# A change to a kernel

A Trainium2 kernel in raw Bass. Each change is traced through the code before it is run; then its result is given, and at the end why.

## The inputs

From the reference program:

~~~python
D_MODEL = 1024
BATCH = 1
SEQ = 256
DEPTH = 2
RMS_EPS = 1e-5
SSD_EXPAND = 2
SSD_INNER = SSD_EXPAND * D_MODEL
SSD_HEAD_DIM = 64
SSD_HEADS = SSD_INNER // SSD_HEAD_DIM
SSD_STATE = 128
SSD_GROUPS = 4
SSD_HPG = SSD_HEADS // SSD_GROUPS
SSD_CONV = 4
SSD_CHUNK = 128
SSD_CONV_CH = SSD_INNER + 2 * SSD_GROUPS * SSD_STATE
ATTN_HEAD_DIM = 128
ATTN_KV_HEADS = D_MODEL // ATTN_HEAD_DIM
ATTN_PATTERNS = ((128, 1), (512, 4), (2048, 16))
ATTN_N_PAT = len(ATTN_PATTERNS)
ATTN_Q_HEADS = ATTN_N_PAT * ATTN_KV_HEADS
ATTN_OUT = ATTN_KV_HEADS * ATTN_HEAD_DIM
ATTN_BLOCK = 128
ROPE_THETA = 500000.0
ROPE_DIM = ATTN_HEAD_DIM // 4
FFN_HIDDEN = -(-8 * D_MODEL // (3 * 256)) * 256
_SEGMENTS = (SSD_INNER, SSD_CONV_CH, SSD_HEADS, ATTN_Q_HEADS * ATTN_HEAD_DIM,
             ATTN_OUT, ATTN_OUT, D_MODEL, D_MODEL)
IN_SPLITS = tuple(int(s) for s in np.cumsum(_SEGMENTS)[:-1])
N_IN = int(sum(_SEGMENTS))
PLE_DIM = 256
MIX_WIDTH = D_MODEL
RET_HEAD_DIM = 128
def setup_inputs(seed=0):
    out = dict(first_inputs(seed))
    for name, value in second_inputs(seed + 1).items():
        if name != "x":
            out[name + "_2"] = value
    return out
def setup_inputs(seed=0):
    import zlib
    import numpy as np
    out = dict(_drawn_inputs(seed))
    spreads = {}
    factors = {'d_skip': 4.931,
     'ssd_norm': 2.779,
     'ret_norm_g_2': 5.82,
     'q_norm_g_2': 8.0,
     'k_norm_g_2': 8.0,
     'ple_norm_g_2': 4.488,
     'rel_bias_2': 6.977}
    for name, (base, spread) in spreads.items():
        noise = np.random.default_rng([zlib.crc32(name.encode()), seed]).standard_normal(out[name].shape)
        drawn = base * np.exp(spread * noise) if base else spread * noise
        out[name] = __import__('jax').numpy.asarray(drawn.astype(out[name].dtype))
    for name, factor in factors.items():
        out[name] = (out[name] * factor).astype(out[name].dtype)
    return out
~~~

## The kernel

This version passes the check below. Parts that the changes do not touch are left out, as marked.

~~~python
from contextlib import ExitStack
import numpy as np
import concourse.bass as bass
from concourse import mybir
F32 = mybir.dt.float32
F32R = mybir.dt.float32r
U16 = mybir.dt.uint16
ALU = mybir.AluOpType
ACT = mybir.ActivationFunctionType
AX = mybir.AxisListType
P = 128
D = 1024
KD = D // P
S = 256
T = S // P
L = 2
INNER, GROUPS, STATE = 2048, 4, 128
HEADS = 32
HPG = HEADS // GROUPS
HD = INNER // HEADS
TAPS = 4
FFN = 2816
KF = FFN // P
EPS1, EPS2 = 1e-5, 1e-6
NEG = -1e30
SCALE = float(P) ** -0.5
PATTERNS = ((128, 1), (512, 4), (2048, 16))
NPAT = len(PATTERNS)
BUCKETS, MAX_DIST = 32, 2048
REV = S + P
RING = 3
CH = 2048
W_COLS = 512
# ... lines 34 to 37 left out
DT_AT = 5120
NT1 = len(TILES1)
SSD_AT = 2 * NT1
ATT_AT = SSD_AT + INNER // 256
OUT_AT = ATT_AT + D // 256
GU_AT = OUT_AT + D // 256
NGU = FFN // 256
DOWN_AT = GU_AT + 2 * NGU
SINGLES = 4
DOWN_FULL = (KF - SINGLES) // 2
# ... lines 48 to 50 left out
FULL_AT = DOWN_AT + SINGLES
PAIRED1 = (OUT_AT - 1, GU_AT - 1, CHUNKS1 - 1)
QUARTERS = ((0, 0), (1, 0), (0, 1), (1, 1))
ACT_TILE = [sum(name[0] not in "xBC" for name in TILES1[:i + 1]) for i in range(NT1)]
VEC_TILE = [sum(name[0] in "xBC" for name in TILES1[:i + 1]) for i in range(NT1)]
# ... lines 56 to 58 left out
PLE_AT = 12
OUT2_AT = 2 * NT2 + 1
GATE_AT = OUT2_AT + D // 256
# ... lines 62 to 64 left out
C_MIX, C_FFN, C_CW, C_CB, C_SN = 0, 8, 16, 112, 136
C_DTB, C_AL, C_DS, C_WDT = 152, 184, 216, 248
N_PAR1 = C_WDT + KD * HEADS
C_NG, C_YW, C_QN, C_KN, C_FG, C_PT = 0, 8, 16, 17, 18, 26
N_PAR2 = C_PT + 2 * S
N_PAR = max(N_PAR1, N_PAR2)
K_ID, K_GAIN, K_TRI, K_LATER, K_STEPS, K_MASK = 0, 136, 144, 272, 400, 528
K_ROPE1 = K_MASK + NPAT * S
K_KDEC = K_ROPE1 + 2 * T * 32
K_HEAD = K_KDEC + 4
N_CONST1 = K_HEAD + HEADS
K_ROPE2 = 0
K_DECAY = K_ROPE2 + 2 * T * P
K_QPOW = K_DECAY + 4 * P
N_CONST2 = K_QPOW + 4 * P
VCH1, SCH1 = 70, 4
def tile_chunk(i):
    return 2 * i + (2 * i >= PLE_AT)
class Chain:
    def __init__(self, sem):
        self.sem, self.base, self.n = sem, 0, 0
    def start(self, base):
        self.base, self.n = base, 0
    def then(self, eng, ins):
        ins.then_inc(self.sem, 1)
        self.n += 1
        eng.wait_ge(self.sem, self.base + self.n)
class Signal:
    def __init__(self, sem, per):
        self.sem, self.per = sem, per
    def at(self, layer, n):
        return layer * self.per + n
def bc(ap, *shape):
    return ap.to_broadcast([P, *shape])
def build(nc, stream, pars, const1, const2, onehot, relb, final_g, ple_g, w_x, out, rev):
    ctx = ExitStack()
    with ctx:
        def sb(name, shape, dt=F32):
            return ctx.enter_context(nc.sbuf_tensor(name, shape, dt))
        def sem(name):
            return ctx.enter_context(nc.semaphore(name))
        W = sb("w_raw", [P, RING, CH])
        WH = sb("w_high", [P, RING, CH], F32R)
        WL = sb("w_low", [P, RING, CH], F32R)
# ... lines 109 to 125 left out
        X = sb("scratch", [P, 16384])
        ps = ctx.enter_context(nc.psum_tensor("ps", [P, 8, 512], F32))
# ... lines 128 to 136 left out
        at = [0]
        def cut(n, start=None):
            if start is None:
                start, at[0] = at[0], at[0] + n
            return X[:, start:start + n]
        def early(name, part, tile, n, dt=F32):
            at_byte = b_at + (part * 24 + tile) * S * 4
            return nc.alloc_sbuf_tensor_at(name, [P, n], dt, offset=at_byte)
# ... lines 145 to 148 left out
        EM = [early(f"ssd_decay{i}", 1, 16 + 4 * i, HPG * P)[:, :].rearrange("p (e l) -> p e l", e=HPG)
              for i in range(2)]
        DR = [early(f"decay_rows{t}", 1, 8 + 4 * t, HPG * P, F32R) for t in range(T)]
        def words(name, at_col, shape):
            return nc.alloc_sbuf_tensor_at(name, [P, *shape], U16, offset=x_at + at_col * 4)
        BC0 = cut(2048)
        BC = BC0.rearrange("p (j s) -> p j s", j=8)
        gate_s = BC0.rearrange("p (t n) -> p t n", t=T)
        Y0 = cut(2048)
        Y = [Y0[:, i * 1024:(i + 1) * 1024].rearrange("p (t n) -> p t n", t=T) for i in range(2)]
        gate_a = Y0.rearrange("p (t n) -> p t n", t=T)
        BTOK_AT = at[0]
# ... lines 161 to 164 left out
        Q_AT = at[0]
# ... lines 166 to 169 left out
        ac_words = [Q0[:, 1024 + i * 512:1536 + i * 512].bitcast(U16).rearrange("p (n h) -> p n h", h=2) for i in range(2)]
        act_half = [words(f"act_halves{i}", i * 512, [1024]) for i in range(2)]
        act_turn = [words(f"act_turned_halves{i}", 1024 + i * 512, [8, P]) for i in range(2)]
        actT = Q0[:, 2048:3072].rearrange("p (i n) -> p i n", i=2)
        actT_words = [Q0[:, 2048 + i * 512:2560 + i * 512].bitcast(U16).rearrange("p (n h) -> p n h", h=2) for i in range(2)]
        E_AT = at[0]
# ... lines 176 to 203 left out
        at[0] = 0
# ... lines 205 to 220 left out
        MV_AT = at[0]
# ... lines 222 to 225 left out
        ST_AT = at[0]
        sT = cut(1024).rearrange("p (t h n) -> p t h n", t=T, h=4)
        V2 = cut(2048)
        ev2 = [V2[:, i * 1024:(i + 1) * 1024].rearrange("p (t n) -> p t n", t=T) for i in range(2)]
# ... lines 230 to 233 left out
        ret_half = [words(f"ret_halves{n}", (ST_AT, MV_AT)[n], [2 * T * 512])[:, :] for n in range(2)]
# ... lines 235 to 247 left out
        def tiny(n):
            sat[0] += n
            return small[:, sat[0] - n:sat[0]]
# ... lines 251 to 285 left out
        def signal(name, per):
            return Signal(sem(name), per)
# ... lines 288 to 290 left out
        step_ps = signal("step_ps", 5)
        bc_ps = signal("bc_ps", 2)
        xt_ps = signal("xt_ps", GROUPS)
        row_ps = signal("row_ps", 2 * GROUPS)
        state_ps = signal("state_ps", GROUPS)
        yd_ps = signal("yd_ps", 2 * GROUPS)
        off_ps = signal("off_ps", GROUPS)
        yt_ps = signal("yt_ps", 2 * GROUPS)
        qk_ps = signal("qk_ps", 1)
        qk_split = signal("qk_split", 7)
        qk_turned = [signal("qk_turned0", 16 * 4), signal("qk_turned1", 16 * 3)]
        score_ps = signal("score_ps", 8)
        pt_ps = signal("pt_ps", 8)
        o_ps = signal("o_ps", 8)
        act_split = signal("act_split", NGU)
        act_turned = signal("act_turned", 16 * NGU)
        t0_done = signal("t0_done", 1)
        att_done = signal("att_done", 3)
        out_done = signal("out_done", 3)
        down_done = signal("down_done", 3)
        tile_out = signal("tile_out", ACT_TILE[-1])
        start_high = signal("start_high", 4)
        merged_high = signal("merged_high", 4)
        ffn_high = signal("ffn_high", 4)
        start_squared = signal("start_squared", 1)
        ffn_squared = signal("ffn_squared", 1)
        start_root = signal("start_root", 1)
        ffn_root = signal("ffn_root", 1)
        rinv_out = signal("rinv_out", 1)
        conv_first = signal("conv_first", 6)
        conv_act = signal("conv_act", 6)
# ... lines 322 to 336 left out
        act_whole = signal("act_whole", NGU)
# ... lines 338 to 369 left out
        act_rows = signal("act_rows", NGU)
# ... lines 371 to 375 left out
        ret_split = signal("ret_split", 2)
# ... lines 377 to 401 left out
        rotated = signal("rotated", 2)
# ... lines 403 to 428 left out
        XT = (2, 5, 8, 11)
        ZT = (6, 9, 12, 14)
        QK = (("k0", 3, 1, 15), ("q0", 7, 1, 21), ("q2", 10, 1, 27), ("q4", 13, 1, 33),
              ("k1", 17, 1, 44), ("q1", 19, 0, 46), ("q3", 20, 2, 46), ("q5", 21, 1, 47))
        QK_SPLIT = (12, 20, 26, 32, 42, 44, 46)
        QK_MERGE = (14, 24, 30, 34, 46, 47, 48)
        QK_LAST = 47
        CONV_AT = 4
        HEAD_AT = (36, 38, 40, 42, 48, 50, 52, 54)
        assert [TILES1.index(q[0]) for q in QK] == [q[1] for q in QK]
        assert all(TILES1[i] == f"x{g}" for g, i in enumerate(XT)) and all(TILES1[i] == f"z{g}" for g, i in enumerate(ZT))
        RET_SPLIT, RET_MERGE = (6, 8), (9, 11)
        def tok(t):
            return slice(t * P, (t + 1) * P)
        def four(ap):
            return ap.rearrange("p (j n) -> p j n", j=4)
        def words_of(ap):
            return ap.rearrange("p t n -> p (t n)").bitcast(U16).rearrange("p (n h) -> p n h", h=2)
        def half_of(i):
            return slice(i * 512, (i + 1) * 512)
        def part_of(w, c, i):
            return w[:, c, i * CH // 2:(i + 1) * CH // 2]
        @block.sync
        def _(sp):
            def load_h(q):
                t, i = QUARTERS[q]
                sp.dma_start(h[:, t, half_of(i)], w_x[t * P:(t + 1) * P, half_of(i)]).then_inc(h_loaded[q], 16)
            def load_rows(l, g, t):
                if g == 0:
                    sp.wait_ge(rows_masked.sem, rows_masked.at(l, 1))
                    sp.wait_ge(cumt_out.sem, cumt_out.at(l, 1))
                else:
                    sp.wait_ge(row_ps.sem, row_ps.at(l, 2 * (g - 1) + t + 1))
                n = t * 2 * HEADS + g * 2 * HPG
                sp.dma_start(DR[t][0:2, :].bitcast(F32), cumT[n:n + 2 * HPG, :].bitcast(F32)).then_inc(rows_loaded[t].sem, 16)
            def turn_qk(l, c):
                for n, at_c in enumerate(QK_SPLIT):
                    if c == at_c + 3:
                        sp.wait_ge(qk_split.sem, qk_split.at(l, n + 1))
                        sp.dma_start_transpose(qk_turn[n].rearrange("p (m r) -> p m r", r=P), qk_half[n])\
                            .then_inc(qk_turned[n % 2].sem, 16)
            def load(idx, slot, block, off, n):
                sp.wait_ge(split_done, idx + 1)
                sp.dma_start(W[:, slot, 0:n], stream[bass.ds(block * P, P), off:off + n]).then_inc(w_loaded[slot], 16)
            def load_half(c, i, loaded):
                sp.dma_start(part_of(W, c, i), stream[c * P:(c + 1) * P, i * CH // 2:(i + 1) * CH // 2]).then_inc(loaded, 16)
            load_h(0)
            load_h(1)
# ... lines 477 to 481 left out
            load_half(1, 1, w_loaded[1])
            sp.dma_start(par[:, :], pars[0:P, :]).then_inc(par_loaded, 16)
            for l in range(L):
                for c in range(1, 70):
# ... lines 486 to 488 left out
                    if l == 0 and c == 2:
                        sp.dma_start(con[:, K_TRI:N_CONST1], const1[:, K_TRI:N_CONST1]).then_inc(masks_loaded, 16)
                    for g, i in enumerate(XT):
                        for t in range(T):
                            if c == (13 if g == 0 else 2 * i + 6 + 2 * t):
                                load_rows(l, g, t)
                sp.wait_ge(ffn_weighted.sem, ffn_weighted.at(l, 4))
                sp.dma_start(par[:, :], pars[bass.ds((l + 1) * P, P), :]).then_inc(par_loaded, 16)
                for c in range(70, CHUNKS1 + 1):
                    k = c - DOWN_AT
                    if c < DOWN_AT:
                        load(l * CHUNKS1 + c, c % RING, l * BLOCKS1 + c, 0, CH)
                    elif c < FULL_AT:
                        load(l * CHUNKS1 + c, c % RING, l * BLOCKS1 + DOWN_AT + k // 2, k % 2 * D, D)
                    else:
                        load(l * CHUNKS1 + c, c % RING, l * BLOCKS1 + c - SINGLES // 2, 0, CH)
                    for j in range(NGU):
                        if c == GU_AT + 2 * j + 8:
                            sp.wait_ge(act_split.sem, act_split.at(l, j + 1))
                            sp.dma_start_transpose(act_turn[j % 2][:, :, :], act_half[j % 2][:, :]).then_inc(act_turned.sem, 16)
            sp.wait_ge(merged_rows.sem, merged_rows.at(L - 1, 4))
            sp.dma_start(M0, final_g).then_inc(final_loaded, 16)
            sp.dma_start(c2, const2).then_inc(tables_loaded, 16)
            sp.dma_start(rev_in[:, 0:REV], onehot).then_inc(rev_loaded, 16)
            sp.dma_start(rev_in[:, REV:REV + 4], relb).then_inc(rev_loaded, 16)
            for l in range(L):
                for c in range(l == 0, CHUNKS2):
                    k = l * CHUNKS2 + c
                    load(BASE2 + k, k % RING, L * BLOCKS1 + k, 0, CH)
                    for n in range(2):
                        if c == RET_SPLIT[n] + 3:
                            sp.wait_ge(ret_split.sem, ret_split.at(l, n + 1))
                            sp.dma_start_transpose(ret_back[n].rearrange("p (m r) -> p m r", r=P), ret_half[n])\
                                .then_inc(ret_turned[n].sem, 16)
                    if l + 1 < L and c == GATE_AT + 2:
                        sp.wait_ge(ret_weighted.sem, ret_weighted.at(l, T))
                        sp.dma_start(par[:, :], pars[bass.ds((l + L + 1) * P, P), :]).then_inc(par_loaded, 16)
            for q, (t, i) in enumerate(QUARTERS):
                sp.wait_ge(out_ready, q + 1)
                sp.dma_start(out[t * P:(t + 1) * P, half_of(i)], h[:, t, half_of(i)]).then_inc(stored, 16)
            sp.wait_ge(par_loaded, 2 * L * 16)
            sp.wait_ge(stored, 4 * 16)
        @block.tensor
        def _(pe):
            def products(o, hi, lo, whi, wlo, start, stop, **kw):
                nc.tensor.matmul(o, hi, whi, start=start, stop=False, **kw)
                nc.tensor.matmul(o, hi, wlo, start=False, stop=False, **kw)
                return nc.tensor.matmul(o, lo, whi, start=False, stop=stop, **kw)
            def turn(o, i):
                return nc.tensor.transpose(o, i, ident)
            pe.wait_ge(late_loaded, 16)
            def start_turn(l, q):
                t, i = QUARTERS[q]
                if l:
                    pe.wait_ge(start_h.sem, start_h.at(l - 1, q + 1))
                else:
                    pe.wait_ge(h_loaded[q], 16)
                if q >= 2:
                    pe.wait_ge(start_weighted.sem, start_weighted.at(l, q - 1))
                for j in range(4):
                    last = turn(ps[:, 4 + q % 2, tok(j)], h[:, t, tok(4 * i + j)])
                last.then_inc(start_cols.sem, 1)
            def merged_turn(l, q):
                t, i = QUARTERS[q]
                pe.wait_ge(merged_rows.sem, merged_rows.at(l, q + 1))
                for j in range(4):
                    last = turn(ps[:, 4 + q, tok(j)], rows[:, t, tok(4 * i + j)])
                last.then_inc(merged_cols.sem, 1)
            def ffn_turn(l, q):
                t, i = QUARTERS[q]
                pe.wait_ge(ffn_h.sem, ffn_h.at(l, q + 1))
                pe.wait_ge(merged_ready.sem, merged_ready.at(l, q + 1))
                for j in range(4):
                    last = turn(ps[:, 4 + q, tok(j)], h[:, t, tok(4 * i + j)])
                last.then_inc(ffn_cols.sem, 1)
# ... lines 564 to 737 left out
            def tiles_of(c):
                if c < ATT_AT:
                    return 2 * (c - SSD_AT), 2 * (c - SSD_AT) + 1
                if c < OUT_AT:
                    return 16 + 2 * (c - ATT_AT), 17 + 2 * (c - ATT_AT)
                if c < GU_AT:
                    return 2 * (c - OUT_AT), 2 * (c - OUT_AT) + 1
                if c < FULL_AT:
                    return (c - DOWN_AT,)
                return SINGLES + 2 * (c - FULL_AT), SINGLES + 2 * (c - FULL_AT) + 1
            def chunk(l, c):
# ... lines 749 to 796 left out
                    def wait_for(t, ks):
                        if ks[0] == 0:
                            pe.wait_ge(tile_out.sem, tile_out.at(l, ACT_TILE[-1] - 1 + t))
                        pe.wait_ge(y_ready.sem, y_ready.at(l, 2 * (ks[0] // 4) + t + 1))
                    by_rows(parts, (0, 1, 2, 3), bH, bL, 0, 15, wait_for, t0_done=t0_done)
                elif c < OUT_AT:
                    def wait_for(t, ks):
                        if ks[0] == 16:
                            pe.wait_ge(ssd_gated.sem, ssd_gated.at(l, t + 1))
                        pe.wait_ge(o_ready.sem, o_ready.at(l, ks[1] - 15))
# ... lines 807 to 811 left out
                    def wait_for(t, ks):
                        pe.wait_ge(merged_ready.sem, merged_ready.at(l, 2 * (ks[0] // 4) + t + 1))
# ... lines 814 to 818 left out
                elif c < DOWN_AT:
                    j, half = (c - GU_AT) // 2, (c - GU_AT) % 2
                    b = 2 * (j % 2)
                    if j >= 2 and half == 0:
                        pe.wait_ge(act_rows.sem, act_rows.at(l, j - 1))
                    for t in range(T):
                        if c in (GU_AT, GU_AT + 1):
# ... lines 826 to 833 left out
                else:
                    def wait_for(t, ks):
                        if c == DOWN_AT and t == 1:
                            pe.wait_ge(act_rows.sem, act_rows.at(l, NGU - 1))
                        pe.wait_ge(act_ready.sem, act_ready.at(l, ks[-1] // 2 + 1))
                    if c in PAIRED1:
# ... lines 840 to 850 left out
            def heads_to_cols(o, src):
                for hh in range(4):
                    for t in range(T):
                        last = turn(ps[:, o + hh // 2, (hh % 2) * S + t * P:(hh % 2) * S + (t + 1) * P], src[:, t, tok(hh)])
                return last
            def ret_turn(l):
                pe.wait_ge(mpt_out.sem, mpt_out.at(l, 1))
                for t in range(T):
                    pe.wait_ge(merged_rows.sem, merged_rows.at(L + l, t + 1))
                    for j in range(4):
                        last = turn(ps[:, 4 + t, tok(j)], rows2[:, t, tok(j)])
                    last.then_inc(merged_cols.sem, 1)
            def mem_turn(l):
                for t in range(T):
                    pe.wait_ge(merged_rows.sem, merged_rows.at(L + l, T + t + 1))
                    for j in range(4):
                        last = turn(ps[:, 4 + t, tok(j)], rows2[:, t, tok(4 + j)])
                    last.then_inc(merged_cols.sem, 1)
            def gate_turn(l, q):
                t, i = QUARTERS[q]
                pe.wait_ge(ffn_h.sem, ffn_h.at(L + l, q + 1))
                for j in range(4):
                    last = turn(ps[:, 4 + q, tok(j)], h[:, t, tok(4 * i + j)])
                last.then_inc(ffn_cols.sem, 1)
            def before2(l, c):
# ... lines 876 to 899 left out
                if c == 11:
                    pe.wait_ge(normed.sem, normed.at(l, 1))
                    pe.wait_ge(kv_out.sem, kv_out.at(l, 1))
                    heads_to_cols(4, ev2[1]).then_inc(mo_t_ps.sem, 1)
                if c == 12:
                    pe.wait_ge(normed.sem, normed.at(l, 2))
                    pe.wait_ge(s_decayed.sem, s_decayed.at(l, 1))
                    heads_to_cols(6, ev2[0]).then_inc(mo_t_ps.sem, 1)
                if c == 13:
                    pe.wait_ge(mo_t_out.sem, mo_t_out.at(l, 1))
# ... lines 910 to 980 left out
                    def wait_for(t, ks):
                        if ks[0] == 0:
                            pe.wait_ge(tile2_out.sem, tile2_out.at(l, NT2 - 1 + t))
                        if ks[0] < 4:
                            pe.wait_ge(merged_ready.sem, merged_ready.at(L + l, t + 1))
                        else:
                            pe.wait_ge(merged_ready.sem, merged_ready.at(L + l, T + t + 1))
# ... lines 988 to 993 left out
                    def wait_for(t, ks):
                        pe.wait_ge(ffn_ready.sem, ffn_ready.at(L + l, 2 * (ks[0] // 4) + t + 1))
# ... lines 996 to 1006 left out
        def _(act):
            chain = scalar_chain
            def done(l, c, base=0):
                act.wait_ge(products_done, l * CHUNKS1 + c + 1 + RING)
            def split_high(l, c):
                n = D if DOWN_AT <= c < FULL_AT else CH
                act.wait_ge(w_loaded[c % RING], (l * (CHUNKS1 // RING) + c // RING + 1) * 16)
                act.wait_ge(products_done, l * CHUNKS1 + c + 1)
                nc.scalar.activation(WH[:, c % RING, 0:n], W[:, c % RING, 0:n], ACT.Copy).then_inc(high_ready, 1)
            def squared(q):
                t, i = QUARTERS[q]
                return nc.scalar.activation(rows[:, t, half_of(i)], h[:, t, half_of(i)], ACT.Square,
                                            accum_out=squares4[:, q:q + 1])
            def high(q, src):
                t, i = QUARTERS[q]
                return nc.scalar.activation(uH[:, 4 * i:4 * i + 4, tok(t)], four(src), ACT.Copy)
            def start_to_high(l, q):
                act.wait_ge(start_weighted.sem, start_weighted.at(l, q + 1))
                high(q, colsF[:, q, :]).then_inc(start_high.sem, 1)
            def ffn_to_high(l, q):
                act.wait_ge(ffn_weighted.sem, ffn_weighted.at(l, q + 1))
                high(q, colsF[:, q, :]).then_inc(ffn_high.sem, 1)
            act.dma_start(con[:, 0:K_TRI], const1[:, 0:K_TRI]).then_inc(late_loaded, 16)
            act.wait_ge(set_up, 1)
            for l in range(L):
# ... lines 1032 to 1042 left out
                else:
                    start_to_high(l, 0)
                    start_to_high(l, 1)
                    act.wait_ge(half_loaded[0], 16)
                    nc.scalar.activation(part_of(WH, 0, 0), part_of(W, 0, 0), ACT.Copy).then_inc(half_high, 1)
                    act.wait_ge(w_loaded[0], 16)
                    nc.scalar.activation(part_of(WH, 0, 1), part_of(W, 0, 1), ACT.Copy).then_inc(high_ready, 1)
                    squared(0)
                    squared(1)
                    start_to_high(l, 2)
                    act.wait_ge(half_loaded[1], 16)
                    nc.scalar.activation(part_of(WH, 1, 0), part_of(W, 1, 0), ACT.Copy).then_inc(half_high, 1)
                start_to_high(l, 3)
                if l == 0:
                    act.wait_ge(w_loaded[1], 16)
                    nc.scalar.activation(part_of(WH, 1, 1), part_of(W, 1, 1), ACT.Copy).then_inc(high_ready, 1)
                if l:
                    act.wait_ge(start_h.sem, start_h.at(l - 1, 4))
# ... lines 1061 to 1066 left out
                act.wait_ge(step_ps.sem, step_ps.at(l, 1))
                nc.scalar.activation(dtT[0:2 * HEADS, :], ps[0:2 * HEADS, 4, 0:S], ACT.Copy).then_inc(dtt_out.sem, 1)
                act.wait_ge(step_ps.sem, step_ps.at(l, 2))
                nc.scalar.activation(rinv_rows, ps[:, 5, 0:S], ACT.Copy).then_inc(rinv_out.sem, 1)
                for c in range(4, CHUNKS1):
                    split_high(l, c)
# ... lines 1073 to 1136 left out
                    if c == 10:
                        act.wait_ge(step_ps.sem, step_ps.at(l, 5))
                        nc.scalar.activation(cumT[:, :], ps[:, 5, 0:P], ACT.Copy).then_inc(cumt_out.sem, 1)
                    if c == 10:
                        act.wait_ge(bc_ps.sem, bc_ps.at(l, 1))
                        nc.scalar.activation(btok, four(ps[:, 4, :]), ACT.Copy).then_inc(btok_out.sem, 1)
                    for n in range(7):
                        if c == QK_MERGE[n]:
# ... lines 1145 to 1158 left out
                    for g, i in enumerate(XT):
                        if c == 2 * i + 8:
                            act.wait_ge(state_ps.sem, state_ps.at(l, g + 1))
                            if g:
                                act.wait_ge(off_ps.sem, off_ps.at(l, g))
                            nc.scalar.activation(state, ps[:, 6, :], ACT.Copy).then_inc(state_out.sem, 1)
                        for t, at_c in ((0, 2 * i + 7), (1, 2 * i + 9)):
                            if c == at_c:
# ... lines 1167 to 1194 left out
                    for n, s in enumerate(HEAD_AT):
                        if c == s + 4:
                            act.wait_ge(pt_ps.sem, pt_ps.at(l, n + 1))
                            if n:
                                act.wait_ge(o_ps.sem, o_ps.at(l, n))
                            nc.scalar.activation(pT, ps[:, 7, 0:S + P], ACT.Copy).then_inc(pt_out.sem, 1)
                        if c == s + 5:
                            act.wait_ge(o_ps.sem, o_ps.at(l, n + 1))
                            nc.scalar.activation(bH[:, 16 + n, :], ps[:, 6, 0:S], ACT.Copy).then_inc(o_high.sem, 1)
                    if c in (OUT_AT, OUT_AT + 1):
                        for q in ((0, 1, 2) if c == OUT_AT else (3,)):
# ... lines 1206 to 1214 left out
                    if c == GU_AT + 1:
                        ffn_to_high(l, 3)
                    if c == GU_AT + 2:
                        act.wait_ge(ffn_h.sem, ffn_h.at(l, 4))
                        squared(2)
                        squared(3).then_inc(ffn_squared.sem, 1)
                    if c == GU_AT + 3:
                        act.wait_ge(ffn_sum.sem, ffn_sum.at(l, 1))
                        nc.scalar.activation(ssum, ssum, ACT.Sqrt, bias=eps1, scale=1.0 / D).then_inc(ffn_root.sem, 1)
                    for j in range(NGU):
                        if c == GU_AT + 2 * j + 4:
                            done(l, GU_AT + 2 * j + 1)
                            if j >= 2:
                                act.wait_ge(act_rows.sem, act_rows.at(l, j - 1))
                            if j == 0:
                                act.wait_ge(ffn_rinv.sem, ffn_rinv.at(l, 1))
                            b = 2 * (j % 2)
                            for t in range(T):
                                ins = nc.scalar.activation(sg[:, j % 2, t, :], ps[:, b + t, 0:256], ACT.Silu, scale=rinv_ff[:, t:t + 1])
                            ins.then_inc(gate_act.sem, 1)
                        if c == GU_AT + 2 * j + 5:
                            act.wait_ge(act_rows.sem, act_rows.at(l, j + 1))
                            nc.scalar.activation(act_half[j % 2][:, :].rearrange("p (h n) -> p h n", h=2),
                                                 ac_words[j % 2].rearrange("p n h -> p h n"), ACT.Copy).then_inc(act_split.sem, 1)
                        if c == GU_AT + 2 * j + 7:
                            act.wait_ge(act_turned.sem, act_turned.at(l, 16 * (j + 1)))
                            if j >= 2:
                                act.wait_ge(act_ready.sem, act_ready.at(l, j - 1))
                            nc.scalar.activation(actT_words[j % 2].rearrange("p n h -> p h n"),
                                                 act_turn[j % 2][:, :, :].rearrange("p (h m) n -> p h (m n)", h=2), ACT.Copy)\
                                .then_inc(act_whole.sem, 1)
                        if c == GU_AT + 2 * j + 8:
                            act.wait_ge(act_whole.sem, act_whole.at(l, j + 1))
                            nc.scalar.activation(bH[:, 2 * j:2 * j + 2, :], actT[:, j % 2, :].rearrange("p (i s) -> p i s", i=2),
                                                 ACT.Copy).then_inc(act_high.sem, 1)
                assert chain.n == SCH1, chain.n
            chain.start(L * SCH1)
            def split2_high(l, c):
                n = l * CHUNKS2 + c
                act.wait_ge(w_loaded[n % RING], ((BASE2 + n) // RING + 1) * 16)
                act.wait_ge(products_done, BASE2 + n + 1)
                nc.scalar.activation(WH[:, n % RING, :], W[:, n % RING, :], ACT.Copy).then_inc(high_ready, 1)
            def done2(l, c):
                act.wait_ge(products_done, l * CHUNKS2 + (BASE2 + c + 1 + RING))
            def squared_quarter(q):
                t, i = QUARTERS[q]
                return nc.scalar.activation(dump[q], h[:, t, half_of(i)], ACT.Square, accum_out=squares4[:, q:q + 1])
            def start2_to_high(l, q):
                act.wait_ge(start_weighted.sem, start_weighted.at(L + l, q + 1))
                high(q, cols2[:, q, :]).then_inc(start_high.sem, 1)
            def start2_squared(l, q):
                act.wait_ge(start_h.sem, start_h.at(L + l - 1, q + 1))
                squared_quarter(q).then_inc(squared2.sem, 1)
            def gate_to_high(l, q):
                act.wait_ge(ffn_cols.sem, ffn_cols.at(L + l, q + 1))
                high(q, ps[:, 4 + q, :]).then_inc(ffn_high.sem, 1)
            def gate_sigmoid(l, q):
                t, i = QUARTERS[q]
                if q < 3:
                    act.wait_ge(down_done.sem, down_done.at(L + l, q + 1))
                else:
                    done2(l, CHUNKS2 - 1)
                act.wait_ge(ffn_rinv.sem, ffn_rinv.at(L + l, 1))
                nc.scalar.activation(sg2[:, t, half_of(i)], ps[:, 2 * t + i, :], ACT.Sigmoid, scale=rinv_g[:, t:t + 1])\
                    .then_inc(gate2_out.sem, 1)
            def tile2(l, i):
# ... lines 1281 to 1287 left out
                if name == "mk":
                    act.wait_ge(ret_split.sem, ret_split.at(l, 2))
                elif name == "mq":
                    act.wait_ge(ret_split.sem, ret_split.at(l, 1))
                    act.wait_ge(kdec_ready.sem, kdec_ready.at(l, 1))
                elif name in ("rz", "mz"):
# ... lines 1294 to 1303 left out
            def emb_to_rows(l, t):
                if t == 0:
                    act.wait_ge(ple_done.sem, ple_done.at(l, 1))
                else:
                    done2(l, PLE_AT)
                act.wait_ge(qd_ready.sem, qd_ready.at(l, 1))
                nc.scalar.activation(emb[:, t, :], ps[:, 2 * t:2 * t + 2, :].rearrange("p b n -> p (b n)"), ACT.Copy)\
                    .then_inc(emb_out.sem, 1)
            for l in range(L):
# ... lines 1313 to 1334 left out
                for c in range(2, CHUNKS2):
# ... lines 1336 to 1341 left out
                    if c == 18:
                        act.wait_ge(mix_ps.sem, mix_ps.at(l, 5))
                        nc.scalar.activation(mpT0, four(ps[:, 5, :]), ACT.Copy)
                        nc.scalar.activation(mpT1, ps[:, 6:8, :].rearrange("p b (j s) -> p (b j) s", j=2), ACT.Copy).then_inc(mpt_out.sem, 1)
                        for t in range(T):
                            act.wait_ge(ret_weighted.sem, ret_weighted.at(l, t + 1))
                            nc.scalar.activation(uH[:, 0:4, tok(t)], four(cols2[:, 2 + t, :]), ACT.Copy).then_inc(merged_high.sem, 1)
                    if c == 19:
                        tile2(l, 7)
# ... lines 1351 to 1361 left out
                        act.wait_ge(start2_sum.sem, start2_sum.at(l, 2))
                        nc.scalar.activation(ssum, ssum, ACT.Sqrt, bias=eps2, scale=1.0 / D).then_inc(start2_root.sem, 1)
                    if c % 2 == 0 and 4 <= c <= 12:
                        tile2(l, c // 2 - 2)
                    if c == 5 and l == 0:
                        act.wait_ge(rev_ps, 1)
                        for b in range(2):
                            ins = nc.scalar.activation(rev_rows[:, 2 * b:2 * b + 2, :], ps[:, 4 + 2 * b:6 + 2 * b, 0:REV], ACT.Copy)
                        ins.then_inc(rev_out, 1)
                        act.wait_ge(rev_out, 1)
                        act.dma_start(rev, rev_rows.rearrange("p h j -> p (h j)")).then_inc(rev_stored, 16)
                    if c == 8 and l == 0:
                        act.wait_ge(rev_stored, 16)
                        act.dma_start(bias, bass.AP(rev.tensor, P - 1, [[4 * REV - 1, P], [REV, 4], [1, S]])).then_inc(bias_loaded, 16)
                    for n in range(2):
                        if c == RET_SPLIT[n]:
                            act.wait_ge(rotated.sem, rotated.at(l, n + 1))
                            nc.scalar.activation(ret_half[n].rearrange("p (h n) -> p h n", h=2),
                                                 words_of(ev2[n]).rearrange("p n h -> p h n"), ACT.Copy).then_inc(ret_split.sem, 1)
                        if c == RET_MERGE[n]:
                            act.wait_ge(ret_turned[n].sem, ret_turned[n].at(l, 16))
                            for t in range(T):
                                ins = nc.scalar.activation(
                                    (rkT, rqT)[n][:, :, tok(t)].bitcast(U16).rearrange("p j (r h) -> p h j r", h=2),
                                    ret_back[n].rearrange("p (h t j r) -> p h t j r", h=2, t=T, j=4)[:, :, t], ACT.Copy)
                            ins.then_inc(ret_t_out.sem, 1)
                    if c == 10:
                        act.wait_ge(mix_ps.sem, mix_ps.at(l, 1))
                        nc.scalar.activation(kvs, four(ps[:, 4, :]), ACT.Copy).then_inc(kv_out.sem, 1)
                    for n, at_c in enumerate((11, 13, 16)):
                        if c == at_c:
                            act.wait_ge(head_sum.sem, head_sum.at(l, n + 1))
                            nc.scalar.activation(head_ss[n], head_ss[n], ACT.Sqrt, bias=eps2, scale=1.0 / P).then_inc(head_root.sem, 1)
                    if c == 14:
# ... lines 1396 to 1407 left out
                    if c == 20:
                        for t in range(T):
                            act.wait_ge(merged_cols.sem, merged_cols.at(L + l, T + t + 1))
                            nc.scalar.activation(uH[:, 4:8, tok(t)], four(ps[:, 4 + t, :]), ACT.Copy).then_inc(merged_high.sem, 1)
                        for t in range(T):
                            act.wait_ge(emb_out.sem, emb_out.at(l, t + 1))
# ... lines 1414 to 1435 left out
        def _(pool):
            pool.wait_ge(late_loaded, 16)
            pool.wait_ge(masks_loaded, 16)
            nc.gpsimd.tensor_copy(steps_r[:, :], steps)
            nc.gpsimd.tensor_copy(tri_r[:, :], tri)
            nc.gpsimd.tensor_copy(later_r[:, :], later).then_inc(ones_ready, 1)
            for l in range(L):
                pool.wait_ge(step_ps.sem, step_ps.at(l, 1))
                pool.wait_ge(set_up, 1)
                for t in range(T):
                    ins = nc.gpsimd.tensor_tensor(out=DR[t][:, :].rearrange("p (e l) -> p e l", e=HPG),
                                                  in0=bc(con[:, K_ID + 1:K_ID + 1 + P].unsqueeze(1), HPG, P),
                                                  in1=bc(never.unsqueeze(2), HPG, P), op=ALU.mult)
                ins.then_inc(rows_masked.sem, 1)
                for n in range(7):
                    pool.wait_ge(roped.sem, roped.at(l, n + 1))
                    if n == 3:
                        pool.wait_ge(group_root.sem, group_root.at(l, 3))
                    if n == 4:
                        pool.wait_ge(state_out.sem, state_out.at(l, GROUPS))
                    if n == 6:
                        pool.wait_ge(qk_out.sem, qk_out.at(l, 5))
                    nc.gpsimd.tensor_copy(qk_half[n].rearrange("p (h n) -> p h n", h=2),
                                          words_of(ev[QK[n][2]]).rearrange("p n h -> p h n")).then_inc(qk_split.sem, 1)
            def by_head(a):
                return a.rearrange("p (h n) -> p h n", h=4)
            pool.wait_ge(tables_loaded, 16)
            for l in range(L):
                pool.wait_ge(rotated.sem, rotated.at(l, 1))
                nc.gpsimd.tensor_tensor(out=by_head(kdec), in0=by_head(ev2[0][:, 0, :]), in1=bc(kdec_c.unsqueeze(2), 4, P),
                                        op=ALU.mult).then_inc(kdec_ready.sem, 1)
                pool.wait_ge(ret_t_out.sem, ret_t_out.at(l, 2))
                nc.gpsimd.tensor_tensor(out=qdT, in0=rqT[:, :, P:S], in1=qpow, op=ALU.mult).then_inc(qd_ready.sem, 1)
        @block.vector
        def _(dve):
            chain = vector_chain
            def tt(o, a, b, op):
                return nc.vector.tensor_tensor(out=o, in0=a, in1=b, op=op)
            def split_low(l, c):
                n = D if DOWN_AT <= c < FULL_AT else CH
                dve.wait_ge(high_ready, l * CHUNKS1 + c + 1)
                tt(WL[:, c % RING, 0:n], W[:, c % RING, 0:n], WH[:, c % RING, 0:n].bitcast(F32), ALU.subtract).then_inc(split_done, 1)
            def quarter(q, of=(0, 1, 2, 3)):
                t, i = QUARTERS[q]
                return ps[:, of[2 * t + i], :]
            def start_add(l, q):
                t, i = QUARTERS[q]
                if q < 3:
                    dve.wait_ge(down_done.sem, down_done.at(l - 1, q + 1))
                else:
                    dve.wait_ge(products_done, l * CHUNKS1 + RING)
                nc.vector.scalar_tensor_tensor(out=h[:, t, half_of(i)], in0=quarter(q, (6, 7, 2, 3)), scalar=rinv_ff[:, t:t + 1],
                                               in1=h[:, t, half_of(i)], op0=ALU.mult, op1=ALU.add).then_inc(start_h.sem, 1)
            def weighted(q, src, gain):
                i = QUARTERS[q][1]
                return tt(four(colsF[:, q, :]), four(src), bc(gain[:, 4 * i:4 * i + 4].unsqueeze(2), 4, P), ALU.mult)
            def low(q, src):
                t, i = QUARTERS[q]
                u = uH[:, 4 * i:4 * i + 4, tok(t)].bitcast(F32)
                return tt(uL[:, 4 * i:4 * i + 4, tok(t)], four(src), u, ALU.subtract)
            def start_weigh(l, q):
                dve.wait_ge(start_cols.sem, start_cols.at(l, q + 1))
                weighted(q, ps[:, 4 + q % 2, :], par[:, C_MIX:C_MIX + KD] if l else gain0).then_inc(start_weighted.sem, 1)
            def start_low(l, q):
                dve.wait_ge(start_high.sem, start_high.at(l, q + 1))
                low(q, colsF[:, q, :]).then_inc(start_ready.sem, 1)
            def merge(l, q):
                t, i = QUARTERS[q]
                if q < 3:
                    dve.wait_ge(att_done.sem, att_done.at(l, q + 1))
                else:
                    dve.wait_ge(products_done, l * CHUNKS1 + OUT_AT + RING)
                chain.then(dve, tt(gate_a[:, t, half_of(i)], gate_a[:, t, half_of(i)], quarter(q), ALU.mult))
                tt(rows[:, t, half_of(i)], gate_a[:, t, half_of(i)], gate_s[:, t, half_of(i)], ALU.add).then_inc(merged_rows.sem, 1)
            def merged_low(l, q):
                dve.wait_ge(merged_high.sem, merged_high.at(l, q + 1))
                low(q, ps[:, 4 + q, :]).then_inc(merged_ready.sem, 1)
            def ffn_add(l, q):
                t, i = QUARTERS[q]
                if q < 3:
                    dve.wait_ge(out_done.sem, out_done.at(l, q + 1))
                else:
                    dve.wait_ge(products_done, l * CHUNKS1 + GU_AT + RING)
                tt(h[:, t, half_of(i)], h[:, t, half_of(i)], quarter(q), ALU.add).then_inc(ffn_h.sem, 1)
            def ffn_weigh(l, q):
                dve.wait_ge(ffn_cols.sem, ffn_cols.at(l, q + 1))
                weighted(q, ps[:, 4 + q, :], par[:, C_FFN:C_FFN + KD]).then_inc(ffn_weighted.sem, 1)
            def ffn_low(l, q):
                dve.wait_ge(ffn_high.sem, ffn_high.at(l, q + 1))
                low(q, colsF[:, q, :]).then_inc(ffn_ready.sem, 1)
# ... lines 1526 to 1555 left out
            for l in range(L):
# ... lines 1557 to 1601 left out
                def two(a):
                    return a.rearrange("p (t n) -> p t n", t=T)
                for c in range(4, CHUNKS1):
# ... lines 1605 to 1674 left out
                        def heads(a):
                            return a.rearrange("p (e d) -> p e d", e=HPG)
# ... lines 1677 to 1788 left out
                    for j in range(NGU):
                        if c == GU_AT + 2 * j + 4:
                            dve.wait_ge(gate_act.sem, gate_act.at(l, j + 1))
                            if j >= 2:
                                dve.wait_ge(act_split.sem, act_split.at(l, j - 1))
                            b = 2 * (j % 2)
                            for t in range(T):
                                ins = tt(ac[:, j % 2, :, t, :], sg[:, j % 2, t, :].rearrange("p (k n) -> p k n", k=2),
                                         ps[:, b + t, 256:512].rearrange("p (k n) -> p k n", k=2), ALU.mult)
                            ins.then_inc(act_rows.sem, 1)
                        if c == GU_AT + 2 * j + 8:
                            dve.wait_ge(act_high.sem, act_high.at(l, j + 1))
# ... lines 1801 to 1804 left out
            def heads8(a):
                return a.rearrange("p t (h n) -> p t h n", h=4)
            def by_head(a):
                return a.rearrange("p (t h) -> p t h", t=T)
            def split2_low(l, c):
                n = l * CHUNKS2 + c
                dve.wait_ge(high_ready, BASE2 + n + 1)
                tt(WL[:, n % RING, :], W[:, n % RING, :], WH[:, n % RING, :].bitcast(F32), ALU.subtract).then_inc(split_done, 1)
            def gate_add(l, q, ready):
                t, i = QUARTERS[q]
                dve.wait_ge(emb_ready.sem, emb_ready.at(l, 1))
                dve.wait_ge(gate2_out.sem, gate2_out.at(l, q + 1))
                chain.then(dve, tt(sg2[:, t, half_of(i)], sg2[:, t, half_of(i)], emb[:, t, half_of(i)], ALU.mult))
                tt(h[:, t, half_of(i)], h[:, t, half_of(i)], sg2[:, t, half_of(i)], ALU.add).then_inc(ready, 1)
            def start2_add(l, q):
                if l:
                    gate_add(l - 1, q, start_h.sem)
                else:
                    start_add(L, q)
            def start2_weigh(l, q):
                i = QUARTERS[q][1]
                dve.wait_ge(start_cols.sem, start_cols.at(L + l, q + 1))
                tt(four(cols2[:, q, :]), four(ps[:, 4 + q % 2, :]), bc(gains[:, 4 * i:4 * i + 4].unsqueeze(2), 4, P), ALU.mult)\
                    .then_inc(start_weighted.sem, 1)
            def start2_low(l, q):
                dve.wait_ge(start_high.sem, start_high.at(L + l, q + 1))
                low(q, cols2[:, q, :]).then_inc(start_ready.sem, 1)
            def out2_add(l, q):
                t, i = QUARTERS[q]
                if q < 3:
                    dve.wait_ge(out_done.sem, out_done.at(L + l, q + 1))
                else:
                    dve.wait_ge(products_done, l * CHUNKS2 + (BASE2 + GATE_AT + RING))
                if l:
                    ins = tt(h[:, t, half_of(i)], h[:, t, half_of(i)], quarter(q), ALU.add)
                else:
                    ins = nc.vector.scalar_tensor_tensor(out=h[:, t, half_of(i)], in0=h[:, t, half_of(i)], scalar=fix[:, t:t + 1],
                                                         in1=quarter(q), op0=ALU.mult, op1=ALU.add)
                ins.then_inc(ffn_h.sem, 1)
            def gate_low(l, q):
                dve.wait_ge(ffn_high.sem, ffn_high.at(L + l, q + 1))
                low(q, ps[:, 4 + q, :]).then_inc(ffn_ready.sem, 1)
            def normalised(l, n, src):
                dve.wait_ge(head_root.sem, head_root.at(l, n + 1))
                chain.then(dve, nc.vector.reciprocal(head_ss[n], head_ss[n]))
                return tt(heads8(src), heads8(src), bc(by_head(head_ss[n]).unsqueeze(3), T, 4, P), ALU.mult)
            dve.wait_ge(tables_loaded, 16)
            for l in range(L):
# ... lines 1853 to 1868 left out
                for c in range(2, CHUNKS2):
# ... lines 1870 to 1883 left out
                    if c == 17:
                        dve.wait_ge(tile2_out.sem, tile2_out.at(l, NT2 - 1))
                        for t in range(T):
                            tt(rows2[:, t, 0:512], rt[:, t, :], ev2[1][:, t, :], ALU.mult).then_inc(merged_rows.sem, 1)
                    if c == 18:
                        for t in range(T):
# ... lines 1890 to 1936 left out
                    for n, at_c in enumerate((5, 7)):
                        if c == at_c:
                            dve.wait_ge(tile2_out.sem, tile2_out.at(l, n + 1))
                            half = P // 2
                            for t in range(T):
# ... lines 1942 to 1945 left out
                                ins = tt(xx, xx, rr, ALU.add)
                            ins.then_inc(rotated.sem, 1)
                    if c == 12:
                        dve.wait_ge(mix_ps.sem, mix_ps.at(l, 2))
# ... lines 1950 to 1957 left out
                    for n, at_c in enumerate((11, 13)):
                        if c == at_c:
                            normalised(l, n, ev2[1 - n]).then_inc(normed.sem, 1)
                    for n, at_c in enumerate((13, 14)):
                        if c == at_c:
# ... lines 1963 to 2018 left out
    def table(theta, width):
        half = width // 2
        inv = np.float32(theta) ** (-np.arange(half, dtype=np.float32) / np.float32(half))
        ang = (pos[:, None] * inv.astype(np.float32)[None, :]).astype(np.float32)
        c, s = np.cos(ang), np.sin(ang)
        both = [np.concatenate([c, c], 1), np.concatenate([-s, s], 1)]
        return [b.reshape(T, P, width).transpose(1, 0, 2).reshape(P, T * width) for b in both]
# ... lines 2026 to 2043 left out
def by_tile(w, start):
    t = w[:, start:start + 512].reshape(2, 4, P, 512)
    return t.transpose(0, 2, 1, 3).reshape(2, P, CH)
def by_rows(w):
    return w.reshape(-1, 2, P, D).transpose(0, 2, 1, 3).reshape(-1, P, CH)
def by_pairs(w):
    t = w.reshape(2, 4, P, 2, NGU, 256).transpose(4, 0, 2, 1, 3, 5)
    return t.reshape(2 * NGU, P, CH)
def columns(v):
    return v.reshape(-1, P).T
# ... lines 2054 to 2096 left out
def kernel(**inputs):
    import concourse.bacc as bacc
    from concourse.bass_utils import run_bass_kernel_spmd
    arrays = lay_out({k: np.asarray(v) for k, v in inputs.items()})
    nc = bacc.Bacc("TRN2", target_bir_lowering=False, num_devices=1, dynamic_dma_scratch_size=1024)
    args = {n: nc.dram_tensor(f"in_{n}", a.shape, F32, kind="ExternalInput").ap() for n, a in arrays.items()}
    out = nc.dram_tensor("out", (S, D), F32, kind="ExternalOutput").ap()
    rev = nc.dram_tensor("rev", (P, 4 * REV), F32, kind="Internal").ap()
    args["w_x"] = args.pop("x")
    build(nc, out=out, rev=rev, **args)
    r = run_bass_kernel_spmd(nc, [{f"in_{n}": a for n, a in arrays.items()}], core_ids=[0])
    return r.results[0]["out"].reshape(1, S, D)
~~~

## The check

Each version is built for the chip and then run in the instruction-level simulator with its race detector on. The run must end, and the outputs must be finite and agree with the reference within bounds. A version can fail by a data race, a semaphore race, a deadlock, NaN or inf, wrong values, a read of memory that it has not written, or a refusal by the build. The simulator fills memory that was never written with NaN and refuses most reads of bytes that still belong to an earlier tile.

## Change 1, to the kernel above

~~~diff
--- before.py
+++ after.py
@@ -303,7 +303,7 @@
         pt_ps = signal("pt_ps", 8)
         o_ps = signal("o_ps", 8)
         act_split = signal("act_split", NGU)
-        act_turned = signal("act_turned", 16 * NGU)
+        act_turned = [signal(f"act_turned{i}", 16 * ((NGU + 1 - i) // 2)) for i in range(2)]
         t0_done = signal("t0_done", 1)
         att_done = signal("att_done", 3)
         out_done = signal("out_done", 3)
@@ -505,7 +505,7 @@
                     for j in range(NGU):
                         if c == GU_AT + 2 * j + 8:
                             sp.wait_ge(act_split.sem, act_split.at(l, j + 1))
-                            sp.dma_start_transpose(act_turn[j % 2][:, :, :], act_half[j % 2][:, :]).then_inc(act_turned.sem, 16)
+                            sp.dma_start_transpose(act_turn[j % 2][:, :, :], act_half[j % 2][:, :]).then_inc(act_turned[j % 2].sem, 16)
             sp.wait_ge(merged_rows.sem, merged_rows.at(L - 1, 4))
             sp.dma_start(M0, final_g).then_inc(final_loaded, 16)
             sp.dma_start(c2, const2).then_inc(tables_loaded, 16)
@@ -1232,12 +1232,8 @@
                             for t in range(T):
                                 ins = nc.scalar.activation(sg[:, j % 2, t, :], ps[:, b + t, 0:256], ACT.Silu, scale=rinv_ff[:, t:t + 1])
                             ins.then_inc(gate_act.sem, 1)
-                        if c == GU_AT + 2 * j + 5:
-                            act.wait_ge(act_rows.sem, act_rows.at(l, j + 1))
-                            nc.scalar.activation(act_half[j % 2][:, :].rearrange("p (h n) -> p h n", h=2),
-                                                 ac_words[j % 2].rearrange("p n h -> p h n"), ACT.Copy).then_inc(act_split.sem, 1)
                         if c == GU_AT + 2 * j + 7:
-                            act.wait_ge(act_turned.sem, act_turned.at(l, 16 * (j + 1)))
+                            act.wait_ge(act_turned[j % 2].sem, act_turned[j % 2].at(l, 16 * (j // 2 + 1)))
                             if j >= 2:
                                 act.wait_ge(act_ready.sem, act_ready.at(l, j - 1))
                             nc.scalar.activation(actT_words[j % 2].rearrange("p n h -> p h n"),
@@ -1374,10 +1370,6 @@
                         act.wait_ge(rev_stored, 16)
                         act.dma_start(bias, bass.AP(rev.tensor, P - 1, [[4 * REV - 1, P], [REV, 4], [1, S]])).then_inc(bias_loaded, 16)
                     for n in range(2):
-                        if c == RET_SPLIT[n]:
-                            act.wait_ge(rotated.sem, rotated.at(l, n + 1))
-                            nc.scalar.activation(ret_half[n].rearrange("p (h n) -> p h n", h=2),
-                                                 words_of(ev2[n]).rearrange("p n h -> p h n"), ACT.Copy).then_inc(ret_split.sem, 1)
                         if c == RET_MERGE[n]:
                             act.wait_ge(ret_turned[n].sem, ret_turned[n].at(l, 16))
                             for t in range(T):
@@ -1457,6 +1449,12 @@
                         pool.wait_ge(qk_out.sem, qk_out.at(l, 5))
                     nc.gpsimd.tensor_copy(qk_half[n].rearrange("p (h n) -> p h n", h=2),
                                           words_of(ev[QK[n][2]]).rearrange("p n h -> p h n")).then_inc(qk_split.sem, 1)
+                for j in range(NGU):
+                    pool.wait_ge(act_rows.sem, act_rows.at(l, j + 1))
+                    if j >= 2:
+                        pool.wait_ge(act_whole.sem, act_whole.at(l, j - 1))
+                    nc.gpsimd.tensor_copy(act_half[j % 2][:, :].rearrange("p (h n) -> p h n", h=2),
+                                          ac_words[j % 2].rearrange("p n h -> p h n")).then_inc(act_split.sem, 1)
             def by_head(a):
                 return a.rearrange("p (h n) -> p h n", h=4)
             pool.wait_ge(tables_loaded, 16)
@@ -1464,6 +1462,10 @@
                 pool.wait_ge(rotated.sem, rotated.at(l, 1))
                 nc.gpsimd.tensor_tensor(out=by_head(kdec), in0=by_head(ev2[0][:, 0, :]), in1=bc(kdec_c.unsqueeze(2), 4, P),
                                         op=ALU.mult).then_inc(kdec_ready.sem, 1)
+                for n in range(2):
+                    pool.wait_ge(rotated.sem, rotated.at(l, n + 1))
+                    nc.gpsimd.tensor_copy(ret_half[n].rearrange("p (h n) -> p h n", h=2),
+                                          words_of(ev2[n]).rearrange("p n h -> p h n")).then_inc(ret_split.sem, 1)
                 pool.wait_ge(ret_t_out.sem, ret_t_out.at(l, 2))
                 nc.gpsimd.tensor_tensor(out=qdT, in0=rqT[:, :, P:S], in1=qpow, op=ALU.mult).then_inc(qd_ready.sem, 1)
         @block.vector
~~~

### Trace

1. Hunks in order.
- `act_turned` becomes two semaphores with per-layer counts 16 * ((NGU + 1 - i) // 2).
- The SP transpose of `act_half[j % 2]` increments `act_turned[j % 2]`.
- The scalar split at `GU_AT + 2 * j + 5` is removed, and the scalar merge at +7 waits on `act_turned[j % 2]` at 16 * (j // 2 + 1).
- The scalar `ret_half[n]` split at c = 6 and 8 is removed.
- GpSimd gains 11 copies `ac_words[j % 2]` -> `act_half[j % 2]` per first-half layer, incrementing `act_split`.
- GpSimd gains two copies `ev2[n]` -> `ret_half[n]` per second-half layer, incrementing `ret_split`, between `kdec` and `qdT`.

2. Semaphore arithmetic. NGU = 2816 // 256 = 11. For i = 0 the count is 16 * 6 = 96, matching j = 0, 2, 4, 6, 8, 10. For i = 1 it is 16 * 5 = 80, matching j = 1, 3, 5, 7, 9. In layer 0, j = 0 waits for 16, j = 5 for 48 on semaphore 1, and j = 10 for 96. In layer 1, j = 0 waits for 112 and j = 1 for 96. All are reachable and exact.

3. Can two transposes in flight fill one count? The Trainium skill (DMA page) warns that two DMAs sharing a semaphore can satisfy a wait too early. Transposes j and j + 1 can now be in flight together, but they use different semaphores. Transpose j + 2 needs `act_split.at(l, j + 3)`. The GpSimd copy behind that waits `act_whole.at(l, j + 1)`, which is raised by the merge of j after its own full wait. At most one transpose per semaphore is in flight. Both come from SP, hence one transposing stream.

4. `act_half[j % 2]` write after read. The copy for j = 2 waits `act_whole.at(l, 1)`. The merge of j = 0 had waited `act_turned[0]` >= 16, so the DMA had finished reading `act_half[0]`. The middle j = 6 waits act_whole 5 (merge of 4) and the last, j = 10, waits 9 (merge of 8). For j = 0 and 1 the region is columns 0 to 1023 of the scratch, which `gate_s` also holds. The printed vector readers in `merge` precede `act_rows` in the vector stream. The `act_rows` producer also waits `gate_act`, which follows the earlier scalar work. The old scalar copy had the same `act_rows` wait.

5. `act_turn[j % 2]` write after read. Formerly the scalar engine did merge j - 2 at `GU_AT + 2j + 3` and split j at +5, so `act_split` covered it. Now the explicit `pool.wait_ge(act_whole.sem, act_whole.at(l, j - 1))` before the copy carries the same fact to SP. Closed by that line.

6. `ac` reuse. The vector engine writes `ac[:, j % 2]` for j >= 2 after `act_split.at(l, j - 1)`, which is the GpSimd copy of j - 2 now. GpSimd reads after `act_rows.at(l, j + 1)`. Both directions hold. Across layers, the layer 1 start needs the down products, which need `act_ready`, `act_high`, `act_whole`, `act_turned` and thus every GpSimd copy.

7. What else did the removed scalar wait on `act_rows` protect? `sg[:, j % 2]` is rewritten after `act_rows.at(l, j - 1)`, still printed. `actT` is rewritten after `act_ready.at(l, j - 1)`, still printed. The merge's `act_turned` wait implies `act_split` and so `act_rows` of j.

8. Did SP lose order against scalar work before it loads `M0`, `c2` and `rev_in`? `act_split` number 11 used to follow the merge of j = 9 at `GU_AT + 25` in scalar order. Now it does not. SP still runs its loads to `CHUNKS1`, each waiting `split_done` for a chunk three earlier. Those low splits follow high splits well after `GU_AT + 25`. The order remains.

9. Deadlock in the first half? GpSimd reaches the new loop after seven qk copies, whose SP transposes end at c = 49. Copy j needs vector work at `GU_AT + 2j + 4` and a scalar merge at +3. The scalar merge of j at +7 needs the SP transpose, issued after load +8, which needs the low split of +5. None of these needs a later item. In layer 1 GpSimd starts with `step_ps`, which can only follow completion of its layer 0 copies. No cycle.

10. Operand legality. All new operands are SBUF and U16 on both sides. `ac_words` is [P, 512, 2] permuted to [P, 2, 512], and `act_half` is 1024 words seen as [P, 2, 512]. `words_of(ev2[n])` gives 1024 word pairs, and `ret_half` has 2 * 2 * 512 = 2048 words. The existing qk copy has this form. U16 values are below 2^24, exact through fp32. Each core handles its own partitions, and neither copy reads a preceding GpSimd output, so the skill's warning about unsynchronised Q7 cores does not bite.

11. `ret_half` data flow. Copy n waits `rotated.at(l, n + 1)`, the in-place rotation of `ev2[n]`. SP waits `ret_split.at(l, n + 1)` before transposing at c = 9 and 11. The tile that waits `ret_split` 2 is "mk", and "mq" waits `ret_split` 1 with `kdec_ready`. These waits now cross engines, and they protect the next contents of `ev2`. GpSimd increments in order n = 0, 1, so the counts name the right copy.

12. Deadlock in the second half? GpSimd does `kdec` (rotated 1), copy 0, copy 1 (rotated 2), then waits `ret_t_out` 2. The merges at c = 9 and 11 need `ret_turned`, which needs only copies already issued. `rotated` 2 comes at vector c = 7 after tile 1, scalar c = 6. Body `tile2` is partly left out, but its printed waits on `ret_split` and `kdec_ready` point to work that precedes the `ret_t_out` wait. No cycle.

13. Earlier write into `ret_half`? The regions are `ST_AT` (shared with `sT`) and `MV_AT`. Copy 1 was formerly after the scalar `rev_stored` wait at c = 8; it may now run right after `rotated` 2. If `rev_rows` shared `MV_AT`, the DMA storing it could still be reading. The placement of `rev_rows` is in left-out lines, so this stays unresolved. `ret_half[0]` was already written at c = 6 without that wait. The same doubt applies to `ret_back[1]`, whose placement is left out. For `sT`, previous-layer readers finish before the next layer's first tile, and hence before `rotated` 1. The new `sT` contents depend on the turned data.

14. Other hidden code: `before`, `before2`, `chunk`, `chunk2` and `tile2` are partly left out. No printed line still uses `act_turned` as a single signal.

15. Weighing: no printed line shows a fault. The riskiest new access is the GpSimd overwrite of `act_half[j % 2]` with the transpose that follows into `act_turn[j % 2]`, closed by the `act_whole.at(l, j - 1)` wait. The remaining doubt is a possible race through hidden placement at `MV_AT`. The forecast is a pass.

Verdict before the run: it passes the check (chance of passing: 84 in 100).

### Result

The version passed the check. It also gave the right result on a Trainium2 chip.

## Why change 1 passed

A near version failed with a semaphore race:

~~~text
SemaphoreRace: SP (I-285) increments semaphore 125:act_turned from 16 to 32 and is not ordered after Activation (I-9547)'s wait for it >= 16, which can be met by SP (I-279) (incremented it to 16) and also by this update: on hardware the wait may pass after either.
~~~

From that version to this one:

~~~diff
--- before.py
+++ after.py
@@ -304,5 +304,5 @@
         o_ps = signal("o_ps", 8)
         act_split = signal("act_split", NGU)
-        act_turned = signal("act_turned", 16 * NGU)
+        act_turned = [signal(f"act_turned{i}", 16 * ((NGU + 1 - i) // 2)) for i in range(2)]
         t0_done = signal("t0_done", 1)
         att_done = signal("att_done", 3)
@@ -506,5 +506,5 @@
                         if c == GU_AT + 2 * j + 8:
                             sp.wait_ge(act_split.sem, act_split.at(l, j + 1))
-                            sp.dma_start_transpose(act_turn[j % 2][:, :, :], act_half[j % 2][:, :]).then_inc(act_turned.sem, 16)
+                            sp.dma_start_transpose(act_turn[j % 2][:, :, :], act_half[j % 2][:, :]).then_inc(act_turned[j % 2].sem, 16)
             sp.wait_ge(merged_rows.sem, merged_rows.at(L - 1, 4))
             sp.dma_start(M0, final_g).then_inc(final_loaded, 16)
@@ -1234,5 +1234,5 @@
                             ins.then_inc(gate_act.sem, 1)
                         if c == GU_AT + 2 * j + 7:
-                            act.wait_ge(act_turned.sem, act_turned.at(l, 16 * (j + 1)))
+                            act.wait_ge(act_turned[j % 2].sem, act_turned[j % 2].at(l, 16 * (j // 2 + 1)))
                             if j >= 2:
                                 act.wait_ge(act_ready.sem, act_ready.at(l, j - 1))
~~~

In the kernel before the change, the scalar engine ran both sides. At `GU_AT + 7` it took the merge of j = 0, with its `act_turned` wait, and then the split of j = 1. Transpose 1 could not start until the wait for transpose 0 had passed.

With the split on GpSimd, copy 1 waits only for `act_rows.at(l, 2)`, since `if j >= 2:` exempts it. Later copies wait `act_whole.at(l, j - 1)`, the merge of j - 2. Transposes j and j + 1 may therefore be in flight together.

The near version counted both on one semaphore. Its message says that the scalar wait for `>= 16` can be met by I-279 or by I-285, which raises it from 16 to 32. These are likely transposes 0 and 1 of the first layer.

Here `.then_inc(act_turned[j % 2].sem, 16)` and the wait for `16 * (j // 2 + 1)` separate them. The next increment of the same semaphore is transpose j + 2. It needs copy j + 2, which waits `act_whole.at(l, j + 1)`, raised by the merge that already passed its wait.

The deciding rule comes from the message, and the DMA skill page supports it: two DMAs in flight sharing a semaphore can fill each other's count.

The trace in hindsight. The forecast was right. Step 3 decided it, and step 2 gave its counts: 96 and 80 per layer, then 112 and 96 for the first two waits of layer 1. Recounted, both hold.

Step 15 names the `act_half` overwrite as the riskiest access, while the near run failed on the shared count; step 3 had closed that separately.

Step 13 left the placement of `rev_rows` and `ret_back[1]` open because those lines are left out; the pass leaves no race there in the simulator. The chip gave the right result in its run, which does not by itself prove an order. Step 12 leaned on the printed part of `tile2`, and its no-deadlock claim held.

To carry over. When a copy that feeds a DMA moves off the engine that also waits for that DMA's completion, check whether two such DMAs can now be in flight on one semaphore. With slots that alternate, give each slot its own semaphore and recount its per-layer total and its waits.
